# A change to a kernel

A Trainium2 kernel in Tile. Each change is traced through the code before it is run; then its result is given, and at the end why.

## The inputs

From the reference program:

~~~python
D_MODEL = 1024
BATCH = 1
SEQ = 2048
DEPTH = 1
CHUNK = 64
MIX_WIDTH = D_MODEL
RET_WIDTH = MIX_WIDTH // 2
RWKV_WIDTH = MIX_WIDTH - RET_WIDTH
RET_HEADS = 4
RET_HEAD_DIM = RET_WIDTH // RET_HEADS
RWKV_HEAD_DIM = 64
RWKV_HEADS = RWKV_WIDTH // RWKV_HEAD_DIM
DECAY_LORA = 64
AAA_LORA = 64
GATE_LORA = 128
RWKV_COLS = 3 * RWKV_WIDTH + DECAY_LORA + AAA_LORA + GATE_LORA
IN_COLS = 4 * RET_WIDTH + RWKV_COLS
N_GROUPS = 4
EXPERTS_PER_GROUP = 8
N_EXPERTS = N_GROUPS * EXPERTS_PER_GROUP
TOP_K = 2
D_EXPERT = 512
MOE_BLOCK = 128
ROPE_BASE = 10000.0
NORM_EPS = 1e-6
RET_GN_EPS = 1e-5
RWKV_GN_EPS = 64e-5
kernel_name = 'hymba_retnet_rwkv7_hiermoe_block'
_drawn_inputs = setup_inputs
def setup_inputs(seed: int = 0) -> dict:
    key = jax.random.key(seed)
    ks = jax.random.split(key, 24)
    L, D = DEPTH, D_MODEL
    nrm = lambda k, shape, s: jax.random.normal(k, shape, jnp.float32) * s
    return {
        'x': nrm(ks[0], (BATCH, SEQ, D), 1.0),
        'norm1_gain': 1.0 + nrm(ks[1], (L, D), 0.02),
        'w_in': nrm(ks[2], (L, D, IN_COLS), D ** -0.5),
        'ret_gn_gain': 1.0 + nrm(ks[3], (L, RET_WIDTH), 0.02),
        'rwkv_mu': jax.random.uniform(ks[4], (L, RWKV_COLS), jnp.float32),
        'rwkv_w0': nrm(ks[5], (L, RWKV_WIDTH), 0.5) + 0.5,
        'rwkv_w_up': nrm(ks[6], (L, DECAY_LORA, RWKV_WIDTH), 0.5 * DECAY_LORA ** -0.5),
        'rwkv_a0': nrm(ks[7], (L, RWKV_WIDTH), 0.5),
        'rwkv_a_up': nrm(ks[8], (L, AAA_LORA, RWKV_WIDTH), 0.5 * AAA_LORA ** -0.5),
        'rwkv_g_up': nrm(ks[9], (L, GATE_LORA, RWKV_WIDTH), GATE_LORA ** -0.5),
        'rwkv_k_k': 0.85 + nrm(ks[10], (L, RWKV_WIDTH), 0.05),
        'rwkv_k_a': 1.0 + nrm(ks[11], (L, RWKV_WIDTH), 0.05),
        'rwkv_r_k': nrm(ks[12], (L, RWKV_HEADS, RWKV_HEAD_DIM), 0.1),
        'rwkv_gn_gain': 1.0 + nrm(ks[13], (L, RWKV_WIDTH), 0.02),
        'w_out': nrm(ks[14], (L, MIX_WIDTH, D), MIX_WIDTH ** -0.5),
        'norm2_gain': 1.0 + nrm(ks[15], (L, D), 0.02),
        'w_route_group': nrm(ks[16], (L, D, N_GROUPS), D ** -0.5),
        'b_route_group': nrm(ks[17], (L, N_GROUPS), 0.01),
        'w_route_expert': nrm(ks[18], (L, D, N_EXPERTS), D ** -0.5),
        'b_route_expert': nrm(ks[19], (L, N_EXPERTS), 0.01),
        'w_gate': nrm(ks[20], (L, N_EXPERTS, D, D_EXPERT), D ** -0.5),
        'w_up': nrm(ks[21], (L, N_EXPERTS, D, D_EXPERT), D ** -0.5),
        'w_down': nrm(ks[22], (L, N_EXPERTS, D_EXPERT, D), D_EXPERT ** -0.5),
        'final_norm_gain': 1.0 + nrm(ks[23], (D,), 0.02),
    }
def setup_inputs(seed=0):
    import zlib
    import numpy as np
    out = dict(_drawn_inputs(seed))
    spreads = {}
    factors = {'ret_gn_gain': 13.111,
     'rwkv_k_k': 24.046,
     'rwkv_gn_gain': 14.589,
     'b_route_group': 24.42,
     'b_route_expert': 14.198,
     'final_norm_gain': 8.472,
     'norm2_gain': 4.261}
    for name, (base, spread) in spreads.items():
        noise = np.random.default_rng([zlib.crc32(name.encode()), seed]).standard_normal(out[name].shape)
        drawn = base * np.exp(spread * noise) if base else spread * noise
        out[name] = __import__('jax').numpy.asarray(drawn.astype(out[name].dtype))
    for name, factor in factors.items():
        out[name] = (out[name] * factor).astype(out[name].dtype)
    return out
~~~

## The kernel

This version passes the check below. Parts that the changes do not touch are left out, as marked.

~~~python
import math
from contextlib import ExitStack
import numpy as np
import concourse.bass as bass
import concourse.tile as tile
from concourse import mybir
F32 = mybir.dt.float32
F32R = mybir.dt.float32r
BF16 = mybir.dt.bfloat16
I32 = mybir.dt.int32
AF = mybir.ActivationFunctionType
ALU = mybir.AluOpType
AX = mybir.AxisListType
PSUM = bass.MemoryType.PSUM
DRAM = bass.MemoryType.DRAM
S = 2048
TS = 2176
D = 1024
G = 512
NG = S // G
SG = 256
C0 = math.exp(-0.5)
PRI, PRW, PRF, PRC, PRO = 9000, 6000, 6000, 7000, 0
PB = (2,) * 7 + (1, 1)
HL2 = 2
HLD = {2: 4}
FB = (3, 3, 3, 3, 2, 1, 1)
NRAW, NSP = 7, ((2, 1, 1), (2, 1, 1), (2, 1, 1))
SPLITS = ("av ap av vp", "av ap av av", "av ap av vp")
PRP, PRQ, PRN, PRA, PRM, PRT = 3000, 9000, 8, 6, 0, 0
RSC = 128.0 ** -0.5
PC = {"mu": (0, 14), "w0": (14, 4), "a0": (18, 4), "k_k": (22, 4), "k_a": (26, 4), "r_k": (30, 4),
      "gn": (34, 4), "rgn": (38, 4)}
CC = {}
# ... lines 35 to 37 left out
    def add(name, a):
        a = np.asarray(a, np.float32).reshape(128, -1)
        off = sum(x.shape[1] for x in parts)
        CC[name] = (off, a.shape[1])
        parts.append(a)
    same = (p[:, None] // 64 == p[None, :] // 64).astype(np.float32)
# ... lines 44 to 63 left out
def _xident():
    xi = np.zeros((4, 32, 8, 32), np.float32)
    for q in range(4):
        for r in range(8):
            xi[q, :, r, 4 * r + q] = 1.0
    return xi.reshape(128, 8, 32)
# ... lines 70 to 72 left out
    def add(name, a):
        a = np.asarray(a, np.float32)
        off[name] = (sum(x.shape[1] for x in parts), a.shape[1])
        parts.append(a)
# ... lines 77 to 86 left out
def _rope_tables():
    half = 64
    inv = np.float32(10000.0) ** (-(np.arange(half, dtype=np.float32)) / np.float32(half))
    inv = (10000.0 ** (-np.arange(half, dtype=np.float64) / half)).astype(np.float32)
    ang = (np.arange(S, dtype=np.float32)[None, :] * inv[:, None]).astype(np.float32)
    c, s = np.cos(ang.astype(np.float64)), np.sin(ang.astype(np.float64))
    return (np.concatenate([c, c], 0).astype(np.float32), np.concatenate([s, -s], 0).astype(np.float32))
def build(tc, A, out, dbg=None, phases=3):
    nc = tc.nc
    V, SC, GP, PE, SY = nc.vector, nc.scalar, nc.gpsimd, nc.tensor, nc.sync
    es = ExitStack()
    dram = es.enter_context(tc.tile_pool(name="dram", bufs=1, space=DRAM))
    pf_d = dram.tile([14, 128, S], F32, name="pf_d")
    mx_d = dram.tile([8, 128, S], F32, name="mx_d")
    h_d = dram.tile([S, D], F32, name="h_d")
    xt_d = dram.tile([S, D], F32, name="xt_d")
    yb_d = dram.tile([2 * S, D], F32, name="yb_d")
    tab_d = dram.tile([32 * TS, 1], F32, name="tab_d")
    nl_d = dram.tile([16, 32, 32, 32], F32, name="nl_d")
    xl_d = dram.tile([16, 32, 32, 32], F32, name="xl_d")
    def mk(lab):
        if dbg is not None:
            dbg.setdefault("marks", []).append((lab, int(nc.get_next_instruction_name()[2:])))
    def mm(o, l, r, start=True, stop=True):
        PE.matmul(o, l, r, start=start, stop=stop)
    def rsqrt(pool, v, n, tag):
        y = pool.tile([128, n], F32, name=f"rs_y{n}", tag=f"rsy{n}")
        t = pool.tile([128, n], F32, name=f"rs_t{n}", tag=f"rst{n}")
        hx = pool.tile([128, n], F32, name=f"rs_h{n}", tag=f"rsh{n}")
        V.tensor_scalar(y.bitcast(I32), v.bitcast(I32), 1, None, op0=ALU.arith_shift_right)
        V.tensor_scalar(y.bitcast(I32), y.bitcast(I32), -1.0, float(0x5F3759DF), op0=ALU.mult, op1=ALU.add)
        V.tensor_scalar(hx, v, -0.5, None, op0=ALU.mult)
        for _ in range(3):
            V.tensor_tensor(t, y, y, op=ALU.mult)
            V.tensor_tensor(t, t, hx, op=ALU.mult)
            V.scalar_tensor_tensor(y, t, 1.5, y, op0=ALU.add, op1=ALU.mult)
        return y
    def split_w(hl, raw):
        SC.copy(hl[:, 0], raw)
        V.tensor_tensor(hl[:, 1], raw, hl[:, 0].bitcast(F32), op=ALU.subtract)
    def split_ps(ps, dst_h, dst_l):
        SC.copy(dst_h, ps)
        V.tensor_tensor(dst_l, ps, dst_h.bitcast(F32), op=ALU.subtract)
    rw, ga = ExitStack(), ExitStack()
    def opener(stack, side):
        return lambda n, b, **kw: stack.enter_context(tc.tile_pool(name=n, bufs=b, side=side, reuse_waits="tile", **kw))
    lp, gp = opener(rw, "left"), opener(ga, "right")
    tr, rp, sm, cp = lp("tr", 8), lp("rp", 1), lp("sm", 2), lp("cp", 1)
    pb, pr, py, pz = lp("pb", 2, space=PSUM), lp("pr", 1, space=PSUM), lp("py", 1, space=PSUM), lp("pz", 1, space=PSUM)
# ... lines 136 to 138 left out
    if True:
        cst = cp.tile([128, CST.shape[1]], F32, name="cst")
        SY.dma_start(cst, A["cst"])
        csg = gc.tile([128, CSG.shape[1]], F32, name="csg")
        SY.dma_start(csg, A["csg"])
        def cc(n, t=cst):
            o, w = CC[n]
            return t[:, o:o + w]
        ident, blk2, sel2, maskp = cc("ident"), cc("blk2"), cc("sel2"), cc("maskp")
        scanm, dmask, qdec, kdec = cc("scanm"), cc("dmask", csg), cc("qdec", csg), cc("kdec", csg)
        pcol = cp.tile([128, 42], F32, name="pcol")
        SY.dma_start(pcol, A["pcol"])
        def pcl(n, i):
            o, _ = PC[n]
            return pcol[:, o + i:o + i + 1]
        def pcr(n):
            o, w = PC[n]
            return pcol[:, o:o + w]
        pd = cp.tile([128, 14 + 4 * 4], F32, name="pd")
# ... lines 158 to 163 left out
        hrg = cp.tile([128, 4], F32, name="hrg")
        V.tensor_scalar(hrg, pcr("rgn"), 0.5, None, op0=ALU.mult)
        hrk = cp.tile([128, 4], F32, name="hrk")
        V.tensor_scalar(hrk, pcr("r_k"), 0.5, None, op0=ALU.mult)
        lw = cp.tile([128, 2, 512], F32, name="lw")
# ... lines 169 to 171 left out
        g1c = cp.tile([128, 8], F32, name="g1c")
        SY.dma_start(g1c, A["g1c"])
        prevc = cp.tile([128, 14], F32, name="prevc")
        V.memset(prevc, 0.0)
        epsn = cp.tile([128, 1], F32, name="epsn")
        V.memset(epsn, 1e-6)
        sbd = cp.tile([128, 4, 128], F32, name="sbd")
        V.memset(sbd, 0.0)
        srt = gc.tile([128, 4, 128], F32, name="srt")
        V.memset(srt, 0.0)
        inv_ = [cp.tile([128, 4, 2, 128], F32, name=f"inv{i}") for i in range(2)]
        for b_ in inv_:
            GP.memset(b_, 0.0)
        mbd = cp.tile([128, 4, 128], F32, name="mbd")
        GP.memset(mbd, 0.0)
        wbd = cp.tile([128, 4, 128], F32, name="wbd")
        GP.memset(wbd, 0.0)
        def soon():
            return tc.high_priority(offset=PRI)
        def wchunk(src):
            raw = wr.tile([128, 512], F32, name="wraw")
            SY.dma_start(raw, src)
            hl = wh.tile([128, 2, 512], F32R, name="whl")
            with soon():
                SC.copy(hl[:, 0], raw)
                V.tensor_tensor(hl[:, 1], raw, hl[:, 0].bitcast(F32), op=ALU.subtract)
            return hl
        def gemm_fm(i, nT):
            ps = pj.tile([128, 512], F32, name="pj")
            for kh in range(2):
                hl = wchunk(A["win"][i, :, kh * 512:(kh + 1) * 512])
                for k in range(4):
                    wa, wb = (hl[:, z, k * 128:(k + 1) * 128] for z in range(2))
                    n = nT[kh * 4 + k]
                    mm(ps, wa, n[:, 0], kh + k == 0, False)
                    mm(ps, wa, n[:, 1], False, False)
                    mm(ps, wb, n[:, 0], False, kh == 1 and k == 3)
            return ps
        def gemm_v(i, nT):
            ps = [pj.tile([128, 2, 256], F32, name="pj") for _ in range(2)]
# ... lines 212 to 223 left out
        XN = {}
        def norm_a(g):
            xs = []
            ss = sm.tile([128, 4], F32, name="ss1")
            for tt in range(4):
                r0 = g * G + tt * 128
                xt = xp.tile([128, D], F32, name="xt")
                SY.dma_start(xt, A["x"][r0:r0 + 128, :])
                sq = ev.tile([128, 512], F32, name="ev").bitcast(BF16)
# ... lines 233 to 239 left out
        def norm_b(g):
            xs, nT = XN.pop(g), []
            for k in range(8):
                ps = pj.tile([128, 512], F32, name="pj")
                for tt in range(4):
                    PE.transpose(ps[:, tt * 128:(tt + 1) * 128], xs[tt][:, k * 128:(k + 1) * 128], ident)
                n = ntp.tile([128, 2, 512], F32R, name=f"nT{k}")
# ... lines 247 to 252 left out
        def rwkv_proj(g, nT):
            for ti in (12, 13, 4, 5, 6, 7, 0, 1, 2, 3, 8, 9, 10, 11):
                ps = gemm_fm(12 + ti, nT)
                fo = ev.tile([128, 512], F32, name="ev")
# ... lines 257 to 268 left out
        def head_center(y, nh, hd, eps, sq):
            y3 = y.rearrange("p (h d) -> p h d", h=nh)
            s1 = sm.tile([128, nh], F32, name=f"hs{nh}", tag=f"hs{nh}")
            V.tensor_reduce(s1, y3, axis=AX.X, op=ALU.add)
            V.tensor_scalar(s1, s1, -1.0 / hd, None, op0=ALU.mult)
            GP.tensor_tensor(y3, y3, s1[:, :, None].to_broadcast([128, nh, hd]), op=ALU.add)
            SC.activation(sq, y, AF.Square)
            v1 = sm.tile([128, nh], F32, name=f"hv{nh}", tag=f"hv{nh}")
            V.tensor_reduce(v1, sq.rearrange("p (h d) -> p h d", h=nh), axis=AX.X, op=ALU.add)
            V.tensor_scalar(v1, v1, 1.0 / hd, eps, op0=ALU.mult, op1=ALU.add)
            rs = rsqrt(sm, v1, nh, "hn")
            GP.tensor_tensor(y3, y3, rs[:, :, None].to_broadcast([128, nh, hd]), op=ALU.mult)
        ST, FN = {}, {}
        def rwkv_prep(u):
            t0 = u * 128
            mk(f'prep{u}')
            ar = rp.tile([128, 4, 2, 128], F32, name="ar", bufs=2)
            pt = rp.tile([128, 4, 2, 2, 128], F32, name="pt", bufs=2)
            bkt = rp.tile([128, 2, 512], F32, name="bkt", bufs=2)
            uv = rp.tile([128, 2, 512], F32, name="uv", bufs=2)
            bon = rp.tile([128, 4, 128], F32, name="bon", bufs=3)
            wc = rp.tile([128, 4, 2], F32, name="wc", bufs=2)
            def tmp(tag="tr", **kw):
                return tr.tile([128, 512], F32, name=tag, tag=tag, **kw)
            f3 = lambda x: x.rearrange("p (f t) -> p f t", f=4)
            c8 = lambda x: x.rearrange("p (c t) -> p c t", t=64)
            lo = tr.tile([128, 128], F32, name="lo", bufs=1)
            lg = tr.tile([128, 128], F32, name="lg", bufs=3)
# ... lines 297 to 301 left out
            psw = pb.tile([128, 4, 128], F32, name="pb")
            for i in range(4):
                mm(psw[:, i], lw[0:64, 0, i * 128:(i + 1) * 128], lo[0:64], i == 0, i == 3)
            psa = pb.tile([128, 4, 128], F32, name="pb")
# ... lines 306 to 319 left out
            pss = pb.tile([128, 8], F32, name="pb")
            for i in range(4):
                mm(pss, f3(kk2)[:, i], sel2[:, i * 8:(i + 1) * 8], i == 0, i == 3)
            inv8 = sm.tile([128, 8], F32, name="inv8")
# ... lines 324 to 326 left out
            psi = pb.tile([128, 4, 128], F32, name="pb")
# ... lines 328 to 335 left out
            bk = tr.tile([128, 8, 128], F32, name="bk", bufs=1)
# ... lines 337 to 349 left out
            psb = pb.tile([128, 4, 128], F32, name="pb")
            mm(psb.rearrange("p f t -> p (f t)"), blk2, rt)
            V.tensor_tensor(bon, psb, f3(vt), op=ALU.mult)
            psv = pb.tile([128, 512], F32, name="pb")
# ... lines 354 to 362 left out
            for i in range(0, 4, 2):
                for h in range(2):
                    hs = slice(h * 64, h * 64 + 64)
                    psp = pb.tile([128, 4, 128], F32, name="pb")
# ... lines 367 to 372 left out
                pst = pb.tile([128, 2, 2, 128], F32, name="pb")
# ... lines 374 to 382 left out
            ln = rp.tile([128, 32, 32], F32, name="ln")
            xl = rp.tile([128, 8, 32], F32, name="xl")
            tm = rp.tile([128, 80], F32, name="tm")
# ... lines 386 to 397 left out
        def rwkv_inv(u):
# ... lines 399 to 402 left out
            t1s = rp.tile([128, 4, 32], F32, name="t1s")
            t2s = rp.tile([128, 4, 32], F32, name="t2s")
# ... lines 405 to 412 left out
            ps = py.tile([128, 3, 4, 32], F32, name="psi")
# ... lines 414 to 425 left out
        def rwkv_chain(u):
# ... lines 427 to 429 left out
            for c in range(2):
                psr = pr.tile([128, 8, 64], F32, name="psr")
# ... lines 432 to 435 left out
                rs_ = rp.tile([128, 4, 64], F32, name="rs_")
# ... lines 437 to 439 left out
                if c == 0:
                    yt = tr.tile([128, 512], F32, name="yt", bufs=2)
                SC.copy(yt[c * 64:c * 64 + 64], psr[64:128].rearrange("p h v -> p (h v)"))
                psu = pz.tile([128, 4, 64], F32, name="psz")
# ... lines 444 to 448 left out
                pss_ = pz.tile([128, 4, 128], F32, name="psz")
# ... lines 450 to 455 left out
                psy = [q.tile([128, 4, 64], F32, name=n)[0:64] for q, n in ((pz, "psz"), (pr, "psr"))]
# ... lines 457 to 463 left out
        def rwkv_fin(u):
# ... lines 465 to 468 left out
            head_center(yt, 8, 64, 64e-5, py.tile([128, 512], F32, name="psi"))
            psn = py.tile([128, 4, 128], F32, name="psi")
# ... lines 471 to 475 left out
            psg = py.tile([128, 4, 128], F32, name="psi")
# ... lines 477 to 480 left out
        VT = {}
        def ret_head(g, h, nT, cs_t, sn_t):
            def rope(ps, nm):
                t1 = rk.tile([128, 512], F32, name=nm)
                t_2 = ev.tile([128, 512], F32, name="ev")
                with soon():
                    V.tensor_tensor(t1, ps, cs_t, op=ALU.mult)
                    V.tensor_tensor(t_2[0:64], ps[64:128], sn_t[64:128], op=ALU.mult)
                    V.tensor_tensor(t_2[64:128], ps[0:64], sn_t[0:64], op=ALU.mult)
                GP.tensor_tensor(t1, t1, t_2, op=ALU.add)
                return t1
            kT = rope(gemm_fm(4 + h, nT), "kT")
            qT = rope(gemm_fm(h, nT), "qT")
            gs = rk.tile([128, 512], F32, name="gs")
# ... lines 495 to 498 left out
            if h % 2 == 0:
                vtm = gc.tile([128, 4, 256], F32, name="vtm")
# ... lines 501 to 509 left out
        def core(g, h, kT, qT, gs, vtm):
# ... lines 511 to 513 left out
            pst = pk.tile([128, 4, 128], F32, name=pkn)
            for b in range(4):
                PE.transpose(pst[:, b], kT[:, b * 128:(b + 1) * 128], ident)
            ktm = rc.tile([128, 4, 128], F32, name="rc")
            SC.activation(ktm, pst, AF.Copy, scale=kdec[:, h:h + 1])
            pss = pk.tile([128, 4, 128], F32, name=pkn)
# ... lines 520 to 522 left out
            sT = rc.tile([128, 4, 128], F32, name="rc")
            V.tensor_tensor(sT, pss, dmask[:, None, h * 128:(h + 1) * 128].to_broadcast([128, 4, 128]), op=ALU.mult)
            psk = pk.tile([128, 4, 128], F32, name=pkn)
            for b in range(4):
                mm(psk[:, b], ktm[:, b], vtm[:, b, vs], b == 0, b == 3)
            sb = rc.tile([128, 4, 128], F32, name="rc")
# ... lines 529 to 532 left out
            psy = pk.tile([128, 512], F32, name=pkn)
# ... lines 534 to 536 left out
            y = rc.tile([128, 512], F32, name="rc")
            SC.activation(y, psy, AF.Copy, scale=qdec[:, h:h + 1])
            psy = pk.tile([128, 512], F32, name=pkn)
# ... lines 540 to 542 left out
            head_center(y, 4, 128, 1e-5, pk.tile([128, 512], F32, name=pkn))
            psn = pk.tile([128, 512], F32, name=pkn)
            for b in range(4):
                PE.transpose(psn[:, b * 128:(b + 1) * 128], y[:, b * 128:(b + 1) * 128], ident)
            mo = rc.tile([128, 512], F32, name="rc")
# ... lines 548 to 550 left out
        for g in range(NG):
# ... lines 552 to 576 left out
            cs_t = gc.tile([128, 512], F32, name="cs_t")
            sn_t = gc.tile([128, 512], F32, name="sn_t")
# ... lines 579 to 586 left out
    rwp, tpp, accl = lp("rwp", NRAW), lp("tpp", 2, space=PSUM), lp("accl", 3, space=PSUM)
    k2, s2, accr = kp("k2", 1), kp("s2", 2), kp("accr", 3, space=PSUM)
    mrp, wop7, wop, hxp, xhp, mtp = gp("mrp", 2), gp("wop7", 1), gp("wop", 1), gp("hxp", 3), gp("xhp", 2), gp("mtp", 2)
    if True:
        ct = k2.tile([128, CST2.shape[1]], F32, name="ct")
        SY.dma_start(ct, A["cst2"])
        c2 = lambda n: ct[:, C2[n][0]:C2[n][0] + C2[n][1]]
        ident, tris, ones, tokv = c2("ident"), c2("tris"), c2("ones"), c2("tokv")
        i4, i8, eoff = c2("i4"), c2("i8"), c2("eoff")
        g2b = k2.tile([128, D], F32, name="g2b")
        SY.dma_start(g2b, A["g2"].broadcast_to([128, D]))
        wrt = k2.tile([128, 8, 36], F32, name="wrt")
        SY.dma_start(wrt, A["wr"])
        brt = k2.tile([128, 36], F32, name="brt")
        SY.dma_start(brt, A["br"].broadcast_to([128, 36]))
        wgt = k2.tile([128, 16, 2], F32, name="wgt")
        base = k2.tile([128, 32], F32, name="base")
        V.tensor_copy(base, eoff)
        g2c = k2.tile([128, 8], F32, name="g2c")
        SY.dma_start(g2c, A["g2c"])
        V.tensor_tensor(wrt, wrt, g2c[:, :, None].to_broadcast([128, 8, 36]), op=ALU.mult)
        fill = hxp.tile([128, TS // 16], F32, name="w4")
# ... lines 609 to 611 left out
        wo = [(wop7 if k == 7 else wop).tile([128, 2, 1024], F32R, name=f"wo{k}") for k in range(8)]
        for k in range(7, -1, -1):
            for hf in range(2):
                raw = mrp.tile([128, 512], F32, name="mraw")
# ... lines 616 to 618 left out
        def w4(t):
            return rwp.tile([128, D], F32, name="raw") if t >= PRN else hxp.tile([128, D], F32, name="w4")
        def tile2(t):
            r0 = t * 128
            mT = []
            for z in range(1, -1, -1):
                raw = mrp.tile([128, 512], F32, name="mraw").rearrange("p (k t) -> p k t", k=4)
                SY.dma_start(raw, mx_d[z * 4:z * 4 + 4, :, r0:r0 + 128].rearrange("k p t -> p k t"))
                m = mtp.tile([128, 2, 4, 128], F32R, name="mT")
# ... lines 628 to 631 left out
            ps = [accr.tile([128, 512], F32, name="acc") for _ in range(2)]
# ... lines 633 to 644 left out
        def post(tiles):
            t0, n = tiles[0][0], len(tiles)
            ss = s2.tile([128, 2, 2], F32, name="ss")[:, 0:n]
            psl = tpp.tile([128, n, 36], F32, name="tp")
            for q, (t, hx) in enumerate(tiles):
                xT = []
                for hf in range(2):
                    ps = accl.tile([128, 4, 128], F32, name="acc") if t >= PRA else tpp.tile([128, 4, 128], F32, name="tp")
                    for k in range(4):
                        PE.transpose(ps[:, k], hx[:, (hf * 4 + k) * 128:(hf * 4 + k + 1) * 128], ident)
                    xT.append(xhp.tile([128, 4, 128], F32, name="xh"))
                    SC.copy(xT[hf], ps)
                for hf in range(2):
                    sq = xhp.tile([128, 512], BF16, name="sq", bufs=1)
# ... lines 659 to 662 left out
            def sm_(nm, *shape, dt=F32, **kw):
                return s2.tile([128, 2, *shape], dt, name=nm, **kw)[:, 0:n]
            def over(x, m):
                return x[:, :, None].to_broadcast([128, n, m])
            def row(x, m):
                return x[:, None, :].to_broadcast([128, n, m])
# ... lines 669 to 675 left out
            def first(val, m_, iot, nm):
                m = sm_(nm + "m")
                V.tensor_reduce(m, val, axis=AX.X, op=ALU.max)
                eq = sm_(nm + "e", m_)
                V.tensor_tensor(eq, val, over(m, m_), op=ALU.is_equal)
                V.scalar_tensor_tensor(eq, eq, -64.0, row(iot, m_), op0=ALU.mult, op1=ALU.add)
                i = sm_(nm + "i")
                V.tensor_reduce(i, eq, axis=AX.X, op=ALU.min)
                V.tensor_tensor(eq, eq, over(i, m_), op=ALU.is_equal)
                return m, eq
# ... lines 686 to 706 left out
            oh = s2.tile([128, 2, 2, 32], F32, name="oh", bufs=1)[:, :, 0:n]
# ... lines 708 to 712 left out
            psc = tpp.tile([128, n + 1, 32], F32, name="tp")
# ... lines 714 to 719 left out
            sl = s2.tile([128, 2, 2], F32, name="sl")[:, :, 0:n]
# ... lines 721 to 723 left out
            si = s2.tile([128, 2, 2], I32, name="si")[:, :, 0:n]
# ... lines 725 to 749 left out
        with tc.high_priority(offset=PRP):
# ... lines 751 to 753 left out
        hlp = lp("hlp", 12)
        xbp, hdp, htp, yop, xtp, tmp = gp("xbp", 1), gp("hdp", 1), gp("htp", 2), gp("yop", 1), gp("xtp", 2), gp("tmp", 2)
        xbs = [xbp.tile([128, D], F32, name=f"xb{i}") for i in range(2)]
        hd1 = xbp.tile([128, 512], F32, name="hd1")
        for t in (*xbs, hd1):
            GP.memset(t, 0.0)
        zr = xbp.tile([128, 512], BF16, name="zr")
        GP.memset(zr, 0.0)
        RAW = []
        ET = mybir.EngineType
        MS = {ET.PE, ET.Activation, ET.DVE, ET.Pool}
        def raw_load(src):
            raw = rwp.tile([128, D], F32, name="raw")
            SY.dma_start(raw.rearrange("p (k c) -> p k c", k=src.shape[1]) if len(src.shape) == 3 else raw, src)
            RAW.append(raw)
        def chunk(hi, lo):
            raw = RAW.pop(0)
            hl = hlp.tile([128, 2, 1024], F32R, name="hl")
            (SC.copy if hi is SC else hi.tensor_copy)(hl[:, 0], raw)
            lo.tensor_tensor(hl[:, 1], raw, hl[:, 0].bitcast(F32), op=ALU.subtract)
            return hl
        mk("tab")
        tb = k2.tile([32, 192], F32, name="tb")
        SY.dma_start(tb, tab_d.rearrange("(e s) o -> e (s o)", e=32)[:, 0:192])
        vi, ti, pst = [], [], []
        for b in range(2):
            n = 128 - 64 * b
            ps = tpp.tile([n, 32], F32, name="tp")
            PE.transpose(ps, tb[:, b * 128:b * 128 + n], ident[0:32, 0:32])
            vi.append(k2.tile([n, 32], I32, name=f"vi{b}"))
            ti.append(k2.tile([n, 32], I32, name=f"ti{b}"))
            V.tensor_copy(vi[b], ps)
            pst.append(ps)
        def token_of(ti_, v_, n, pool_, nm):
            t = pool_.tile([v_.shape[0], n], F32, name=nm)
            V.tensor_scalar(t, v_, 2047.5, -2048.0, op0=ALU.is_gt, op1=ALU.mult)
            V.tensor_tensor(ti_, t, v_, op=ALU.add)
        for b in range(2):
            token_of(ti[b], pst[b], 32, k2, f"tif{b}")
        cnt = k2.tile([1, 4, 32], F32, name="cnt")
# ... lines 794 to 799 left out
        cni = k2.tile([1, 3, 32], I32, name="cni")
        V.tensor_copy(cni, cnt[:, 1:4])
        anyf = k2.tile([1, 1], F32, name="anyf")
        V.tensor_reduce(anyf, cnt[:, 3], axis=AX.X, op=ALU.add)
        anyi = k2.tile([1, 1], I32, name="anyi")
        V.tensor_copy(anyi, anyf)
        SPL = [[(V if a == "v" else SC, GP if b == "p" else V) for a, b in p.split()] for p in SPLITS]
        XB = {}
        def gather(i):
            e, b = divmod(i, 2)
            xb = xbs[i % 2]
            GP.indirect_dma_start(out=xb[0:128 - 64 * b], out_offset=None, in_=xt_d,
                                  in_offset=bass.IndirectOffsetOnAxis(ap=ti[b][:, e:e + 1], axis=0),
                                  bounds_check=S - 1, oob_is_err=False)
            XB[i] = xb
        XT = {}
        def turn(i, hf):
            if hf == 0:
                XT[i] = xtp.tile([128, 2, 8, 128] if i % 2 == 0 else [128, 8, 128], F32R, name=f"xT{i % 2}")
            xT, xb = XT[i], XB[i]
            ps = tpp.tile([128, 4, 128], F32, name="tp")
            hs = slice(hf * 4, hf * 4 + 4)
            for k in range(4):
                PE.transpose(ps[:, k], xb[:, (hf * 4 + k) * 128:(hf * 4 + k + 1) * 128], ident)
            if i % 2 == 0:
                split_ps(ps, xT[:, 0, hs], xT[:, 1, hs])
            else:
                split_ps(ps[:, :, 0:64], xT[:, hs, 0:64], xT[:, hs, 64:128])
        def stage_src(st):
            e, w = st
            if w < 2:
                src = A["wg" if w == 0 else "wu"][e]
                return [src[c * 256:(c + 1) * 256, :].rearrange("(k p) c -> p k c", p=128) for c in range(4)]
            return [A["wd"][e][c * 128:(c + 1) * 128, :] for c in range(4)]
        stages = [(0, 0), (0, 1)]
        for e in range(1, 32):
            stages += [(e, 0), (e, 1), (e - 1, 2)]
        stages.append((31, 2))
        SRC = [(si, c, s_) for si, st in enumerate(stages) for c, s_ in enumerate(stage_src(st))]
        CH = {si: [] for si in range(len(stages))}
        NL = [0, 0]
        def loads(n):
            while NL[0] < min(n, len(SRC)):
                raw_load(SRC[NL[0]][2])
                NL[0] += 1
        def splits(n):
            for _ in range(n):
                if NL[1] < len(SRC):
                    si, c, _s = SRC[NL[1]]
                    CH[si].append(chunk(*SPL[stages[si][1]][c]))
                    NL[1] += 1
                    loads(NL[1] + NRAW)
        HF = []
        def h_load(n, eng=SY):
            for t in range(len(HF), min(len(HF) + 2 * n, 16), 2):
                ht = hlp.tile([128, 2, D], F32, name="hl")
                eng.dma_start(ht, h_d[t * 128:(t + 2) * 128, :].rearrange("(t p) c -> p t c", p=128))
                HF.extend([ht[:, 0], ht[:, 1]])
        PS, HT, HD = {}, {}, []
        def pair(ps, lhs, hl, wa_of, nk):
            for k in range(nk):
                wa, wb = wa_of(hl, k)
                if k == 0:
                    mm(ps, lhs[:, k], wa, True, False)
                mm(ps[0:64], lhs[:, k, 0:64], wb, False, False)
                if k:
                    mm(ps, lhs[:, k], wa, False, k == nk - 1)
        def w_in(hl, k):
            return (hl[k // 2][:, z, (k % 2) * 512:(k % 2 + 1) * 512] for z in range(2))
        def w_dn(n):
            return lambda hl, k: (hl[k][:, z, n * 512:(n + 1) * 512] for z in range(2))
        def mms(st, hl, pss, half):
            e, w = st
            n = 4 if w < 2 else 2
            for k in range(half * n, half * n + n):
                first, last = k == 0, k == 2 * n - 1
                if w < 2:
                    wa, wb = w_in(hl, k)
                    xT = XT[2 * e]
                    mm(pss[0], xT[:, 0, k], wa, first, False)
                    mm(pss[0], xT[:, 1, k], wa, False, False)
                    mm(pss[0], xT[:, 0, k], wb, False, last)
                else:
                    hT = HT[2 * e]
                    for n_ in range(2):
                        wa, wb = w_dn(n_)(hl, k)
                        mm(pss[n_], hT[:, 0, k], wa, first, False)
                        mm(pss[n_], hT[:, 1, k], wa, False, False)
                        mm(pss[n_], hT[:, 0, k], wb, False, last)
        def mms64(st, hl, pss):
            e, w = st
            if w < 2:
                pair(pss[0], XT[2 * e + 1], hl, w_in, 8)
            else:
                for n in range(2):
                    pair(pss[n], HT[2 * e + 1], hl, w_dn(n), 4)
        def rows64(ps, dst):
            t = tmp.tile([64, 512], F32, name="lo64")
            SC.copy(t, ps[64:128])
            V.tensor_tensor(dst, ps[0:64], t, op=ALU.add)
        GT = {}
        def gate(i):
            pg = PS.pop((i, 0))[0]
            if i % 2 == 0:
                hd = hdp.tile([128, 512], F32, name="hd0")
                SC.activation(hd, pg, AF.Silu)
            else:
                hd = hd1
                rows64(pg, hd[0:64])
                SC.activation(hd[0:64], hd[0:64], AF.Silu)
            GT[i] = hd
        def hidden(i):
            hd, pu = GT.pop(i), PS.pop((i, 1))[0]
            if i % 2 == 0:
                V.tensor_tensor(hd, hd, pu, op=ALU.mult)
            else:
                up = tmp.tile([64, 512], F32, name="up")
                rows64(pu, up)
                V.tensor_tensor(hd[0:64], hd[0:64], up, op=ALU.mult)
            HD.append((i, hd))
        def hidden_turn(i, hd):
            ps = tpp.tile([128, 4, 128], F32, name="tp")
            for k in range(4):
                PE.transpose(ps[:, k], hd[:, k * 128:(k + 1) * 128], ident)
            if i % 2 == 0:
                hT = htp.tile([128, 2, 4, 128], F32R, name="hT0")
                split_ps(ps, hT[:, 0], hT[:, 1])
            else:
                hT = htp.tile([128, 4, 128], F32R, name="hT1")
                split_ps(ps[:, :, 0:64], hT[:, :, 0:64], hT[:, :, 64:128])
            HT[i] = hT
        def result(i):
            e, b = divmod(i, 2)
            pn = PS.pop((i, 2))
            if e < 30:
                yo = yop.tile([128 - 64 * b, D], F32, name=f"yo{b}")
            else:
                yo = rwp.tile([128, D], F32, name="raw")[0:128 - 64 * b]
            for n in range(2):
                o = yo[:, n * 512:(n + 1) * 512]
                if b:
                    rows64(pn[n], o)
                else:
                    SC.copy(o, pn[n])
            GP.indirect_dma_start(out=yb_d, out_offset=bass.IndirectOffsetOnAxis(ap=vi[b][:, e:e + 1], axis=0),
                                  in_=yo, in_offset=None, bounds_check=2 * S - 1, oob_is_err=False)
        def evict(st):
            e, w = st
            for b in range(2):
                i = 2 * e + b
                if w == 0:
                    gate(i)
                if w == 1:
                    XT.pop(i)
                    hidden(i)
                if w == 2:
                    result(i)
                    HT.pop(i)
        mk("moe")
        FL = {}
        loads(NRAW)
        splits(8)
        for i in range(2):
            gather(i)
        for i in range(2):
            turn(i, 0)
            turn(i, 1)
            gather(i + 2)
        with tc.manual_schedule(engines=MS):
            for si, st in enumerate(stages):
# ... lines 970 to 976 left out
                for b in range(2):
                    PS[(2 * e + b, w)] = [(accl if b else accr).tile([128, 512], F32, name="acc") for _ in range(nps)]
                n0, n1, n2 = NSP[w]
                splits(n0)
                for half in range(2):
                    mms(st, hl, PS[(2 * e, w)], half)
                    if w < 2 and e + 1 < 32:
                        turn(2 * e + 2 + w, half)
                    if HD and w != 1:
                        hidden_turn(*HD.pop(0))
                    splits(n1 if half == 0 else n2)
                if w < 2 and e + 2 < 32:
                    gather(2 * e + 4 + w)
                h_load(HLD.get(len(stages) - si, 0))
                if w == 0:
                    FL[e] = PE.value_load(cni[0:1, 0, e:e + 1], min_val=0, max_val=1)
                fl = FL[e]
                pz_ = PS[(2 * e + 1, w)]
# ... lines 995 to 1002 left out
        gfb = k2.tile([128, D], F32, name="gfb", tag="g2b")
# ... lines 1004 to 1006 left out
        with tc.If(nov > 0):
            with tc.For_i(0, 32, 1) as e:
                nb = nc.values_load(cni[0:1, 2, bass.ds(e, 1)], min_val=0, max_val=15)
                with tc.For_i(0, nb, 1) as j:
                    tc_ = s2.tile([128, 1], F32, name="tc_")
                    SY.dma_start(tc_, tab_d[bass.ds(e * TS + j * 128 + 192, 128), :])
                    vo = s2.tile([128, 1], I32, name="vo")
                    to = s2.tile([128, 1], I32, name="to")
                    V.tensor_copy(vo, tc_)
                    token_of(to, tc_, 1, s2, "tof")
                    xb = xbs[0]
                    GP.indirect_dma_start(out=xb, out_offset=None, in_=xt_d,
                                          in_offset=bass.IndirectOffsetOnAxis(ap=to, axis=0),
                                          bounds_check=S - 1, oob_is_err=False)
                    xT = xtp.tile([128, 8, 128], F32, name="xT1")
                    for hf in range(2):
                        ps = tpp.tile([128, 4, 128], F32, name="tp")
# ... lines 1024 to 1026 left out
                    pgu = [accr.tile([128, 512], F32, name="acc") for _ in range(2)]
                    for m, wn in enumerate(("wg", "wu")):
                        for k in range(8):
                            w = rwp.tile([128, 512], F32, name="raw")
                            SY.dma_start(w, A[wn][bass.ds(e, 1), k * 128:(k + 1) * 128, :].rearrange("o p c -> (o p) c"))
                            mm(pgu[m], xT[:, k], w, k == 0, k == 7)
                    hd = hdp.tile([128, 512], F32, name="hd0")
                    SC.activation(hd, pgu[0], AF.Silu)
                    V.tensor_tensor(hd, hd, pgu[1], op=ALU.mult)
                    ps = tpp.tile([128, 4, 128], F32, name="tp")
                    for k in range(4):
                        PE.transpose(ps[:, k], hd[:, k * 128:(k + 1) * 128], ident)
                    hT = htp.tile([128, 4, 128], F32, name="hT1")
                    V.tensor_copy(hT, ps)
                    py_ = [accl.tile([128, 512], F32, name="acc") for _ in range(2)]
                    for k in range(4):
                        w = rwp.tile([128, D], F32, name="raw")
                        SY.dma_start(w, A["wd"][bass.ds(e, 1), k * 128:(k + 1) * 128, :].rearrange("o p c -> (o p) c"))
                        for n in range(2):
                            mm(py_[n], hT[:, k], w[:, n * 512:(n + 1) * 512], k == 0, k == 3)
                    yo = yop.tile([128, D], F32, name="yo0")
# ... lines 1048 to 1053 left out
        for NB in FB:
            ss = s2.tile([128, NB], F32, name=f"ssf{NB}")
            for i in range(NB):
                t = t0 + i
                if t >= len(HF):
                    ht = rwp.tile([128, D], F32, name="raw")
                    SY.dma_start(ht, h_d[t * 128:(t + 1) * 128, :])
                    HF.append(ht)
                ht = HF[t]
                y1 = rwp.tile([128, D], F32, name="raw")
                y2 = rwp.tile([128, D], F32, name="raw")
                SY.dma_start(y1, yb_d[t * 128:(t + 1) * 128, :])
                SY.dma_start(y2, yb_d[S + t * 128:S + (t + 1) * 128, :])
                V.scalar_tensor_tensor(ht, y1, wgt[:, t, 0:1], ht, op0=ALU.mult, op1=ALU.add)
                V.scalar_tensor_tensor(ht, y2, wgt[:, t, 1:2], ht, op0=ALU.mult, op1=ALU.add)
                SC.activation(y1, ht, AF.Square, accum_out=ss[:, i:i + 1])
            V.tensor_scalar(ss, ss, 1.0 / D, 1e-6, op0=ALU.mult, op1=ALU.add)
            rs = rsqrt(s2, ss, NB, "nf")
# ... lines 1072 to 1103 left out
def kernel(**inputs):
# ... lines 1105 to 1109 left out
    for name, a in prepare(inputs).items():
        arrays[f"in_{name}_dram"] = a
        aps[name] = nc.dram_tensor(f"in_{name}_dram", a.shape, mybir.dt.from_np(a.dtype), kind="ExternalInput").ap()
    out = nc.dram_tensor("out_0_dram", (S, D), F32, kind="ExternalOutput").ap()
# ... lines 1114 to 1118 left out
~~~

## The check

Each version is built for the chip and then run in the instruction-level simulator with its race detector on. The run must end, and the outputs must be finite and agree with the reference within bounds. A version can fail by a data race, a semaphore race, a deadlock, NaN or inf, wrong values, a read of memory that it has not written, or a refusal by the build. The simulator fills memory that was never written with NaN and refuses most reads of bytes that still belong to an earlier tile. Tile gives a tile its slot at its first write; tiles of one tag take their slots in the order in which the code first writes them, while other ready work may be reordered; a deadlock over slots is found when the kernel is built.

## Change 1, to the kernel above

~~~diff
--- before.py
+++ after.py
@@ -20,9 +20,10 @@
 NG = S // G
 SG = 256
 C0 = math.exp(-0.5)
-PRI, PRW, PRF, PRC, PRO = 9000, 6000, 6000, 7000, 0
+PRI, PRW, PRF, PRC, PRO = 5000, 9000, 6000, 9500, 0
 PB = (2,) * 7 + (1, 1)
-HL2 = 2
+HL2 = 0
+NH = 4
 HLD = {2: 4}
 FB = (3, 3, 3, 3, 2, 1, 1)
 NRAW, NSP = 7, ((2, 1, 1), (2, 1, 1), (2, 1, 1))
@@ -773,15 +774,17 @@
             lo.tensor_tensor(hl[:, 1], raw, hl[:, 0].bitcast(F32), op=ALU.subtract)
             return hl
         mk("tab")
-        tb = k2.tile([32, 192], F32, name="tb")
-        SY.dma_start(tb, tab_d.rearrange("(e s) o -> e (s o)", e=32)[:, 0:192])
+        tb = [k2.tile([32 - 16 * b, 128], F32, name=f"tb{b}") for b in range(2)]
+        SY.dma_start(tb[0], tab_d.rearrange("(e s) o -> e (s o)", e=32)[:, 0:128])
+        SY.dma_start(tb[1].rearrange("j (q s) -> j q s", q=2),
+                     tab_d.rearrange("(j q s) o -> j q (s o)", j=16, q=2)[:, :, 128:192])
         vi, ti, pst = [], [], []
         for b in range(2):
-            n = 128 - 64 * b
-            ps = tpp.tile([n, 32], F32, name="tp")
-            PE.transpose(ps, tb[:, b * 128:b * 128 + n], ident[0:32, 0:32])
-            vi.append(k2.tile([n, 32], I32, name=f"vi{b}"))
-            ti.append(k2.tile([n, 32], I32, name=f"ti{b}"))
+            n = 32 - 16 * b
+            ps = tpp.tile([128, n], F32, name="tp")
+            PE.transpose(ps, tb[b], ident[0:n, 0:n])
+            vi.append(k2.tile([128, n], I32, name=f"vi{b}"))
+            ti.append(k2.tile([128, n], I32, name=f"ti{b}"))
             V.tensor_copy(vi[b], ps)
             pst.append(ps)
         def token_of(ti_, v_, n, pool_, nm):
@@ -789,7 +792,7 @@
             V.tensor_scalar(t, v_, 2047.5, -2048.0, op0=ALU.is_gt, op1=ALU.mult)
             V.tensor_tensor(ti_, t, v_, op=ALU.add)
         for b in range(2):
-            token_of(ti[b], pst[b], 32, k2, f"tif{b}")
+            token_of(ti[b], pst[b], 32 - 16 * b, k2, f"tif{b}")
         cnt = k2.tile([1, 4, 32], F32, name="cnt")
         V.tensor_tensor(cnt[:, 0], base[0:1], eoff[0:1], op=ALU.subtract)
         V.tensor_scalar(cnt[:, 1], cnt[:, 0], 128.5, None, op0=ALU.is_gt)
@@ -805,26 +808,25 @@
         V.tensor_copy(anyi, anyf)
         SPL = [[(V if a == "v" else SC, GP if b == "p" else V) for a, b in p.split()] for p in SPLITS]
         XB = {}
-        def gather(i):
-            e, b = divmod(i, 2)
-            xb = xbs[i % 2]
-            GP.indirect_dma_start(out=xb[0:128 - 64 * b], out_offset=None, in_=xt_d,
-                                  in_offset=bass.IndirectOffsetOnAxis(ap=ti[b][:, e:e + 1], axis=0),
+        def gather(b, n):
+            GP.indirect_dma_start(out=xbs[b], out_offset=None, in_=xt_d,
+                                  in_offset=bass.IndirectOffsetOnAxis(ap=ti[b][:, n:n + 1], axis=0),
                                   bounds_check=S - 1, oob_is_err=False)
-            XB[i] = xb
         XT = {}
-        def turn(i, hf):
+        def turn(b, n, hf):
             if hf == 0:
-                XT[i] = xtp.tile([128, 2, 8, 128] if i % 2 == 0 else [128, 8, 128], F32R, name=f"xT{i % 2}")
-            xT, xb = XT[i], XB[i]
+                XT[b, n] = xtp.tile([128, 2, 8, 128], F32R, name=f"xT{b}", bufs=2 - b)
+            xT = XT[b, n]
             ps = tpp.tile([128, 4, 128], F32, name="tp")
             hs = slice(hf * 4, hf * 4 + 4)
             for k in range(4):
-                PE.transpose(ps[:, k], xb[:, (hf * 4 + k) * 128:(hf * 4 + k + 1) * 128], ident)
-            if i % 2 == 0:
+                PE.transpose(ps[:, k], xbs[b][:, (hf * 4 + k) * 128:(hf * 4 + k + 1) * 128], ident)
+            if b == 0:
                 split_ps(ps, xT[:, 0, hs], xT[:, 1, hs])
             else:
-                split_ps(ps[:, :, 0:64], xT[:, hs, 0:64], xT[:, hs, 64:128])
+                pz2 = ps.rearrange("p k (z t) -> p k z t", z=2)
+                xz = xT[:, :, hs].rearrange("p z k t -> p k z t")
+                split_ps(pz2, xz[:, :, :, 0:64], xz[:, :, :, 64:128])
         def stage_src(st):
             e, w = st
             if w < 2:
@@ -837,10 +839,15 @@
         stages.append((31, 2))
         SRC = [(si, c, s_) for si, st in enumerate(stages) for c, s_ in enumerate(stage_src(st))]
         CH = {si: [] for si in range(len(stages))}
-        NL = [0, 0]
+        NL, HF = [0, 0], []
         def loads(n):
-            while NL[0] < min(n, len(SRC)):
-                raw_load(SRC[NL[0]][2])
+            while NL[0] < min(n, len(SRC) + NH):
+                if NL[0] < len(SRC):
+                    raw_load(SRC[NL[0]][2])
+                else:
+                    t = len(HF)
+                    HF.append(rwp.tile([128, D], F32, name="raw"))
+                    SY.dma_start(HF[t], h_d[t * 128:(t + 1) * 128, :])
                 NL[0] += 1
         def splits(n):
             for _ in range(n):
@@ -849,7 +856,6 @@
                     CH[si].append(chunk(*SPL[stages[si][1]][c]))
                     NL[1] += 1
                     loads(NL[1] + NRAW)
-        HF = []
         def h_load(n, eng=SY):
             for t in range(len(HF), min(len(HF) + 2 * n, 16), 2):
                 ht = hlp.tile([128, 2, D], F32, name="hl")
@@ -875,7 +881,7 @@
                 first, last = k == 0, k == 2 * n - 1
                 if w < 2:
                     wa, wb = w_in(hl, k)
-                    xT = XT[2 * e]
+                    xT = XT[0, e]
                     mm(pss[0], xT[:, 0, k], wa, first, False)
                     mm(pss[0], xT[:, 1, k], wa, False, False)
                     mm(pss[0], xT[:, 0, k], wb, False, last)
@@ -889,7 +895,7 @@
         def mms64(st, hl, pss):
             e, w = st
             if w < 2:
-                pair(pss[0], XT[2 * e + 1], hl, w_in, 8)
+                pair(pss[0], XT[1, e // 2][:, e % 2], hl, w_in, 8)
             else:
                 for n in range(2):
                     pair(pss[n], HT[2 * e + 1], hl, w_dn(n), 4)
@@ -931,18 +937,19 @@
         def result(i):
             e, b = divmod(i, 2)
             pn = PS.pop((i, 2))
-            if e < 30:
-                yo = yop.tile([128 - 64 * b, D], F32, name=f"yo{b}")
-            else:
-                yo = rwp.tile([128, D], F32, name="raw")[0:128 - 64 * b]
+            if b == 0 or e % 2 == 0:
+                YO[b] = (yop if e < 30 else rwp).tile([128, D], F32, name=f"yo{b}" if e < 30 else "raw")
+            yo = YO[b]
             for n in range(2):
-                o = yo[:, n * 512:(n + 1) * 512]
+                o = yo[b * (e % 2) * 64:(b * (e % 2) * 64 + 64) if b else 128, n * 512:(n + 1) * 512]
                 if b:
                     rows64(pn[n], o)
                 else:
                     SC.copy(o, pn[n])
-            GP.indirect_dma_start(out=yb_d, out_offset=bass.IndirectOffsetOnAxis(ap=vi[b][:, e:e + 1], axis=0),
-                                  in_=yo, in_offset=None, bounds_check=2 * S - 1, oob_is_err=False)
+            if b == 0 or e % 2:
+                GP.indirect_dma_start(out=yb_d, out_offset=bass.IndirectOffsetOnAxis(ap=vi[b][:, e >> b:(e >> b) + 1], axis=0),
+                                      in_=yo, in_offset=None, bounds_check=2 * S - 1, oob_is_err=False)
+        YO = {}
         def evict(st):
             e, w = st
             for b in range(2):
@@ -950,7 +957,6 @@
                 if w == 0:
                     gate(i)
                 if w == 1:
-                    XT.pop(i)
                     hidden(i)
                 if w == 2:
                     result(i)
@@ -959,12 +965,12 @@
         FL = {}
         loads(NRAW)
         splits(8)
-        for i in range(2):
-            gather(i)
-        for i in range(2):
-            turn(i, 0)
-            turn(i, 1)
-            gather(i + 2)
+        for b in range(2):
+            gather(b, 0)
+        for b in range(2):
+            for hf in range(2):
+                turn(b, 0, hf)
+            gather(b, 1)
         with tc.manual_schedule(engines=MS):
             for si, st in enumerate(stages):
                 e, w = st
@@ -980,13 +986,17 @@
                 splits(n0)
                 for half in range(2):
                     mms(st, hl, PS[(2 * e, w)], half)
-                    if w < 2 and e + 1 < 32:
-                        turn(2 * e + 2 + w, half)
-                    if HD and w != 1:
+                    if w == 1 and e + 1 < 32:
+                        turn(0, e + 1, half)
+                    elif w == 2 and e % 2 == 0 and e < 30:
+                        turn(1, e // 2 + 1, half)
+                    elif HD:
                         hidden_turn(*HD.pop(0))
                     splits(n1 if half == 0 else n2)
-                if w < 2 and e + 2 < 32:
-                    gather(2 * e + 4 + w)
+                if w == 1 and e + 2 < 32:
+                    gather(0, e + 2)
+                elif w == 2 and e % 2 == 0 and e < 28:
+                    gather(1, e // 2 + 2)
                 h_load(HLD.get(len(stages) - si, 0))
                 if w == 0:
                     FL[e] = PE.value_load(cni[0:1, 0, e:e + 1], min_val=0, max_val=1)
@@ -1018,7 +1028,7 @@
                     GP.indirect_dma_start(out=xb, out_offset=None, in_=xt_d,
                                           in_offset=bass.IndirectOffsetOnAxis(ap=to, axis=0),
                                           bounds_check=S - 1, oob_is_err=False)
-                    xT = xtp.tile([128, 8, 128], F32, name="xT1")
+                    xT = xtp.tile([128, 2, 8, 128], F32, name="xT1", bufs=1)[:, 0]
                     for hf in range(2):
                         ps = tpp.tile([128, 4, 128], F32, name="tp")
                         for k in range(4):
@@ -1060,10 +1070,9 @@
                     SY.dma_start(ht, h_d[t * 128:(t + 1) * 128, :])
                     HF.append(ht)
                 ht = HF[t]
-                y1 = rwp.tile([128, D], F32, name="raw")
-                y2 = rwp.tile([128, D], F32, name="raw")
-                SY.dma_start(y1, yb_d[t * 128:(t + 1) * 128, :])
-                SY.dma_start(y2, yb_d[S + t * 128:S + (t + 1) * 128, :])
+                y12 = hlp.tile([128, 2, D], F32, name="hl")
+                SY.dma_start(y12, yb_d.rearrange("(j s) c -> s j c", j=2)[t * 128:(t + 1) * 128])
+                y1, y2 = y12[:, 0], y12[:, 1]
                 V.scalar_tensor_tensor(ht, y1, wgt[:, t, 0:1], ht, op0=ALU.mult, op1=ALU.add)
                 V.scalar_tensor_tensor(ht, y2, wgt[:, t, 1:2], ht, op0=ALU.mult, op1=ALU.add)
                 SC.activation(y1, ht, AF.Square, accum_out=ss[:, i:i + 1])
~~~

### Trace

1. Hunks in order.
- Priorities `PRI`, `PRW` and `PRC` change, `HL2 = 0`, new `NH = 4`.
- `tb` becomes `tb0` [32,128] and `tb1` [16,128], an expert pair per row; `vi`/`ti` become [128,32] and [128,16]; PSUM tag `tp`.
- `token_of` width follows.
- `gather(b, n)` fills all of `xbs[b]`; `turn(b, n, hf)` uses `xT0` with 2 slots and `xT1` [128,2,8,128] with 1 slot.
- `loads` adds four `h_d` loads into tag `raw` (`rwp`, 7 slots); `HF` is defined earlier.
- `mms` and `mms64` take new `XT` keys.
- `result`: `yo1` is shared by a pair and scattered at odd `e`; tag `raw` for `e >= 30`.
- `XT.pop` is removed; the prologue and the stage loop move the turns, gathers and `hidden_turn`.
- The overflow `xT1` is reshaped.
- The final loop loads `y12` into tag `hl` (12 slots) instead of two `raw` tiles.

2. The uses of `HL2` and of the priorities other than `PRI` are left out, as are lines 970 to 976, 995 to 1002 (which hold the `mms64` and `evict` calls), 1004 to 1006 and 1072 to 1103.

3. Table layout. `tab_d` row `(j*2+q)*TS + s` is expert `e = 2j+q`. `tb1[j, q*64+s']` holds slot `128+s'`. After the transpose, partition `q*64+s'` of column `j` holds it. All 128 partitions are written. The contraction is 16 with `ident[0:16, 0:16]`, and the fp32 output [128,16] fits a bank. Both `pst` tiles are live together in the 2 slots of `tp`, and `token_of` then frees them.

4. `turn(1, n, hf)`. `ps[p, k, z*64+t]` is column block `hf*4+k` of token `t` of expert `2n+z`. The high part goes to `xT[p, z, k, 0:64]` and the low part to `64:128`. So `XT[1, e // 2][:, e % 2]` is [128,8,128] with high and low halves, which `pair` reads as `lhs[:, k]` and `lhs[:, k, 0:64]`. The access patterns have partition dim 0 plus three free dims. Both halves together write every byte.

5. Does the single `xT1` slot get overwritten early? The stage order is (0,0), (0,1), (1,0), (1,1), (0,2), (2,0), (2,1), (1,2), (3,0), (3,1), (2,2). `XT[1,0]` is last read in (1,1). `turn(1,1)` runs in (0,2), before (2,0) needs it. `turn(1,2)` runs in (2,2), after (3,1). The last, `turn(1,15)`, runs in (28,2), after (29,1) and before (30,0). `gather(1, e//2+2)` follows the turn that reads `xbs[1]`, up to index 15 at `e = 26`. `gather(0, e+2)` follows `turn(0, e+1)`, up to 31. Every reader precedes the next writer.

6. `hidden_turn` timing, taking `evict` of a stage at the start of the next one or at its own end. `HD` gets two entries after (e,1). For `e = 0` they are turned in (1,0). For `e = 1`, stage (0,2) is taken by `turn(1,1)`, so they go in (2,0), before (1,2). For `e = 2` they go in (1,2), before (2,2). For `e = 3` they go in (4,0). For `e = 31` they go in (30,2), where `e < 30` is false, before (31,2). `HT` is always filled in time. `hT0` has 2 slots: `HT[2]` is written in (2,0), `HT[4]` in (1,2) after `HT[0]` was read in (0,2). `hd0` has one slot: `gate` of (2,0) follows the turns inside (2,0). No cycle arises here.

7. `result` for `b = 1`. Even `e` writes partitions 0:64 and odd `e` writes 64:128 of the same `YO[1]`. The scatter uses column `e >> 1`, which matches step 3. `V.tensor_tensor(dst, ps[0:64], t)` has one PSUM input and one SBUF input, both at partition 0, and only the output starts at 64. The Trainium skill, page "VectorE: DVE Perf Modes", ties the hang and the refusal to SBUF inputs starting apart, which is not the case here. The tile is whole before the scatter.

8. Slots of tag `raw`. `SRC` has 96 × 4 = 384 entries, and every stage splits 4. After the prologue `NL[1] = 8`. After stage `si` it is `8 + 4(si+1)`, so it reaches 384 at the end of stage 93, which is (31,1). `loads(NL[1] + 7)` passes 384 at `NL[1] = 378`. `HF[0..3]` load at 378, 379, 380 and 381, and `min(n, 388)` stops there. At that point chunks 381 to 383 plus four `HF` tiles make 7 slots. After split 384 only the four `HF` tiles remain; they stay live until the final loop. Three slots are free.

9. Results for experts 30 and 31. `result(60)` takes a slot and scatters. `result(61)` takes a slot and holds it. `result(62)` takes the third slot, and `result(63)` writes the held tile and scatters. The peak is 4 + 3 = 7, and each of the three is freed by a scatter. This fits.

10. Overflow block. The `w` tiles cycle through the three free `raw` slots, each freed by its matmul. `XT[1,15]` has no reader after (31,1), so `xT1` is free. Only `[:, 0]` is written and read.

11. Slots of tag `hl`. `h_load(4)` runs at `si = 94` with `len(HF) = 4`: `t = 4, 6, 8, 10`, four tiles holding rows 4 to 11. Weights for stages 94 and 95 hold 8 slots, 12 in total. Stage 93's tiles are freed by its matmuls. In the final loop at most six `HF` tiles of tag `hl` are live, which leaves 6 slots for `y12`, each freed by the Square into `y1`.

12. Final loop, groups 0-2, 3-5, 6-8, 9-11, 12-13, 14, 15. `HF[t]` keeps its index. `HF[0..3]` are released once their groups finish, without needing a later slot in the printed lines. `"(j s) c -> s j c"` gives row `s` and row `S+s`, the same as the old `y1` and `y2`. The output code is not printed.

13. SY queue order. The `HF` loads read `h_d`, written in `post`, and wait for a raw slot freed by a split. The removal of the `y1`/`y2` raw loads drops only their slot waits.

14. Space per partition. `xT1` goes from 2 × 4 KiB to 1 × 8 KiB, no growth. `yo1` stays 4 KiB. `tb` grows from 768 to 1024 bytes, while `vi1`, `ti1` and `tif1` shrink by 64 bytes each. The total cannot be formed from the printed lines, and the growth is small.

15. Weighing. No printed line leads to a failure. The riskiest new access is the reuse of the one `xT1` slot, closed by `elif w == 2 and e % 2 == 0 and e < 30`, which places the turn after the odd expert's (e,1) stage. Next is the `raw` peak of 7, closed by `min(n, len(SRC) + NH)` with `NH = 4`. The residual risk is a slot deadlock from the changed priorities, `HL2` or the placement of `evict` in unprinted lines. The version is expected to pass.

Verdict before the run: it passes the check (chance of passing: 72 in 100).

### Result

The version deadlocked.

~~~text
DeadlockException: Deadlock detected!
Tile raw_24393 (needed by I-24328, BassTileConditionalBlock from kernel.py::1017) is waiting for a slot of tag 'raw' (without tag= or offset=, a tile's tag is its name) of pool 'rwp' (bufs=7); only 4 of that tag's slots are held (by raw_24028, raw_24045, raw_24062, raw_24102), but this control-flow block can't start until as many are free as its body uses.
If the tiles on a line above must be live at the same time, raise bufs= for their tag or give some of them another tag.
  line 1123, in kernel: with _tile.TileContext(nc, schedule_with_timeline_sim=True) as tc:
~~~

## Trying a fix

The message says that the conditional block at kernel.py::1017 needs slots of tag `raw`, that 4 of 7 are held, and that it cannot start until as many are free as its body uses. The held four match `HF[0..3]`, which `NH = 4` makes `loads` put in `raw`; the final loop, after the block, reads them. Three slots remain. The overflow body creates 16 tiles for `wg` and `wu` and 4 for `wd`, 20 under `raw`, likely counted up to all 7. Step 10 wrongly let them cycle through three slots. A repair must bring the body's demand to at most three. Moving the early `HF` loads would undo the prefetch, and `hl` has held tiles too, so two reused tiles inside the body are the narrower cure.

~~~diff
--- before.py
+++ after.py
@@ -1036,7 +1036,8 @@
                         V.tensor_copy(xT[:, hf * 4:hf * 4 + 4], ps)
                     pgu = [accr.tile([128, 512], F32, name="acc") for _ in range(2)]
+                    wv = [rwp.tile([128, D], F32, name="raw") for _ in range(2)]
                     for m, wn in enumerate(("wg", "wu")):
                         for k in range(8):
-                            w = rwp.tile([128, 512], F32, name="raw")
+                            w = wv[k % 2][:, 0:512]
                             SY.dma_start(w, A[wn][bass.ds(e, 1), k * 128:(k + 1) * 128, :].rearrange("o p c -> (o p) c"))
                             mm(pgu[m], xT[:, k], w, k == 0, k == 7)
@@ -1051,5 +1052,5 @@
                     py_ = [accl.tile([128, 512], F32, name="acc") for _ in range(2)]
                     for k in range(4):
-                        w = rwp.tile([128, D], F32, name="raw")
+                        w = wv[k % 2]
                         SY.dma_start(w, A["wd"][bass.ds(e, 1), k * 128:(k + 1) * 128, :].rearrange("o p c -> (o p) c"))
                         for n in range(2):
~~~

The body now creates two `raw` tiles, and three slots are free beside the four `HF` tiles. Each reload of `wv[k % 2]` waits for the matmuls that read it, an order Tile derives from the accesses. Space is unchanged. The remaining risk is a second slot wait in the final loop, whose output lines are left out and may take `raw` or `hl` tiles, or a fault in `xT1` or `y12` that the build had not reached. Chance of passing: 77 in 100.

The patched version passed the check.

The run confirms that cutting the body's `raw` tiles to two lets the build finish and the check pass; it does not give the count the block needed, and the patched version was not run on a chip. The patch cures the fault: the weight loads of the overflow body now share two `raw` tiles. Lines 1024 to 1026 and 1048 to 1053 of the body are left out, so the counts of 20 and two are those of the printed lines. The result does not show whether `nov > 0` held in the check, so the reused tiles may not have been exercised there. The hunks were not run separately. "A repair must bring the body's demand to at most three" is too strict: giving the `HF` tiles another tag, space permitting, would free the slots.

## Why change 1 failed

The deciding rule comes from the message: a control-flow block cannot start until as many slots of a tag are free as its body uses. Here the block waits for slots that are released only by readers placed after it, and those readers also need `y12`, loaded from `yb_d`, which the block writes, so the wait is a cycle. The same `w` lines passed before the change because, in the printed lines, `h_load` prefetched into `hl` and `raw` held `HF` tiles only in the final loop.

On a chip. The build stops while the instructions are being ordered, so no program exists and nothing reaches a chip.

The trace in hindsight. Step 10 went wrong: "The `w` tiles cycle through the three free `raw` slots, each freed by its matmul." It treated the body of `tc.If` as straight-line code and assumed that the block could start with fewer slots free than its body uses. Step 8 already had the needed fact: the four `HF` tiles "stay live until the final loop". Before the change no printed `raw` tile lived across that block, so the passing code gave no evidence for step 10.

Step 15 inherited the error: its "No printed line leads to a failure." is false, and it closed the `raw` risk by `NH = 4` and placed the remaining deadlock risk in priorities and unprinted lines. The counts in steps 8, 9 and 14 hold on recount. The trace named no second fault, and the patched version showed none in the check.

To carry over. When a change makes tiles of a tag live across a control-flow block such as `tc.If`, list the tags that the block's body allocates. If the body takes slots of the same tag and the held tiles are read only after the block, check the free slots against the body's whole use at entry, not against one tile at a time. That use is not simply the count of tiles that the body makes: the printed 20 passed with 7 slots before the change.
